# A change to a kernel

A Trainium2 kernel in raw Bass. Each change is traced through the code before it is run; then its result is given, and at the end why.

## The inputs

From the reference program:

~~~python
D_MODEL = 1024
BATCH = 1
SEQ = 512
DEPTH = 2
CTX_LEN = 256
GRID_W = 64
N_EVEN = (DEPTH + 1) // 2
N_ODD = DEPTH // 2
EPS = 1e-6
N_MOD = 6
D_FF = 4 * D_MODEL
C_HYENA = D_MODEL // 2
HYENA_ORDER = 2
HYENA_SHORT_W = 3
N_BANDS = 16
FILTER_EMB = 1 + 2 * N_BANDS
FILTER_HIDDEN = 64
DECAY_MIN = math.log(100.0) / 1.5
DECAY_MAX = math.log(100.0) / 0.3
DIFF_HEAD_DIM = 64
DIFF_V_DIM = 2 * DIFF_HEAD_DIM
DIFF_HEADS = (D_MODEL // 2) // DIFF_V_DIM
C_DIFF = DIFF_HEADS * DIFF_V_DIM
QK_WIDTH = DIFF_HEADS * 2 * DIFF_HEAD_DIM
HY_WIDTH = 3 * C_HYENA
D_EVEN_IN = HY_WIDTH + 2 * QK_WIDTH + C_DIFF
EVEN_SPLITS = (HY_WIDTH, HY_WIDTH + QK_WIDTH, HY_WIDTH + 2 * QK_WIDTH)
KV_START = HY_WIDTH + QK_WIDTH
ROPE_AXIS = DIFF_HEAD_DIM // 2
ROPE_BASE = 10000.0
Q_BLOCK = 128
D_RNN = 1280
RG_BLOCKS = 16
RG_BS = D_RNN // RG_BLOCKS
RG_CONV_W = 4
RG_CONV_LEFT = 2
RG_C = 8.0
kernel_name = 'hybrid_hyena_diffattn_rglru_dit'
~~~

The reference program's inputs, by name, type and shape:

~~~text
x: float32 [1, 512, 1024]
c: float32 [1, 1024]
ctx: float32 [1, 256, 1024]
c_ctx: float32 [1024]
ada_w: float32 [2, 1024, 6144]
ada_b: float32 [2, 6144]
norm1_g: float32 [2, 1024]
norm2_g: float32 [2, 1024]
mlp_w1: float32 [2, 1024, 4096]
mlp_w2: float32 [2, 4096, 1024]
final_g: float32 [1024]
ev_w_in: float32 [1, 1024, 3072]
ev_w_out: float32 [1, 1024, 1024]
hy_short_w: float32 [1, 3, 1536]
hy_short_b: float32 [1, 1536]
hy_f_w1: float32 [1, 33, 64]
hy_f_b1: float32 [1, 64]
hy_f_w2: float32 [1, 64, 64]
hy_f_b2: float32 [1, 64]
hy_f_w3: float32 [1, 64, 2048]
hy_f_b3: float32 [1, 2048]
hy_f_freq: float32 [1, 64]
hy_f_decay: float32 [1, 2, 2, 512]
hy_bias: float32 [1, 2, 512]
df_lq1: float32 [1, 64]
df_lk1: float32 [1, 64]
df_lq2: float32 [1, 64]
df_lk2: float32 [1, 64]
df_subln_g: float32 [1, 128]
od_w_in: float32 [1, 1024, 2560]
od_w_out: float32 [1, 1280, 1024]
rg_conv_w: float32 [1, 4, 1280]
rg_conv_b: float32 [1, 1280]
rg_wa: float32 [1, 2, 16, 80, 80]
rg_ba: float32 [1, 2, 1280]
rg_wx: float32 [1, 2, 16, 80, 80]
rg_bx: float32 [1, 2, 1280]
rg_lam: float32 [1, 2, 1280]
~~~

## The kernel

This version passes the check below. Parts that the changes do not touch are left out, as marked.

~~~python
import math
from contextlib import ExitStack
import numpy as np
import concourse.bass as bass
from concourse import mybir
F32 = mybir.dt.float32
F32R = mybir.dt.float32r
ALU = mybir.AluOpType
ACT = mybir.ActivationFunctionType
AX = mybir.AxisListType
P = 128
D = 1024
KT = D // P
LAT, CTX = 512, 256
TOK = LAT + CTX
TT = TOK // P
LT, CT = LAT // P, CTX // P
EPS = 1e-6
CH = 512
CHT = CH // P
HEADS = 4
HD = 64
DFF = 4096
DR = 1280
RT = DR // P
RB = 80
NCHUNK = 4
WCOLS = 256
RING = 4
LAM_INIT = 0.8 - 0.6 * math.exp(-0.3 * 0)
ADA_BLOCKS = 6 * D // WCOLS
EVIN_COLS = (0, 1, 10, 11, 2, 3, 4, 5, 6, 7, 8, 9)
B_ADA0 = 0
B_EVIN = B_ADA0 + ADA_BLOCKS
B_EVOUT = B_EVIN + 12
B_MLP0 = B_EVOUT + 4
B_ODIN = B_MLP0 + 32
B_ODOUT = B_ODIN + 10
B_MLP1 = B_ODOUT + 8
BLOCKS = B_MLP1 + 32
U_EVIN = 0
U_EVOUT = U_EVIN + 24
U_MLP0 = U_EVOUT + 8
U_ODIN = U_MLP0 + 64
U_ODOUT = U_ODIN + 20
U_MLP1 = U_ODOUT + 8
ADA_PER_CHUNK = ADA_BLOCKS // NCHUNK
ADA_LOAD = (1, 4, 6, 8, 12, 14)
ADA_AFTER = (1, 3, 5, 9, 11, 13)
TILES = {}
_order = []
for _name, _n, _by in (("xt", KT, "a"), ("khat", 24, "a"), ("hyv", 4, "d"), ("v", 4, "a"), ("hyx", 8, "d"), ("qk", 8, "a"),
                       ("inv0", 4, "d"), ("inv1", 4, "d"), ("wout", KT, "d"),
                       ("mlp0", 0, "")):
    TILES[_name] = len(_order)
    _order += [_by] * _n
_order += (["a"] * 8 + ["d"] * 8) * NCHUNK
for _name, _n, _by in (("g", RT, "a"), ("x", RT, "d"), ("gates", 40, "a"), ("odout", KT, "d"), ("mlp1", 0, "")):
    TILES[_name] = len(_order)
    _order += [_by] * _n
_order += (["a"] * 8 + ["d"] * 8) * NCHUNK
TILES["out"] = len(_order)
_order += ["a"] * LT
UNIT_TILE = ([TILES["hyv"] + _j for _j in range(24)] + [TILES["wout"] + _j for _j in range(8)]
             + [TILES["mlp0"] + _j for _j in range(64)] + [TILES["g"] + _j for _j in range(20)]
             + [TILES["odout"] + _j for _j in range(8)] + [TILES["mlp1"] + _j for _j in range(64)])
LAST_UNIT = {}
for _b, _u, _n, _per in ((B_EVIN, U_EVIN, 12, 2), (B_EVOUT, U_EVOUT, 4, 2), (B_MLP0, U_MLP0, 32, 2),
                         (B_ODIN, U_ODIN, 10, 2), (B_ODOUT, U_ODOUT, 8, 1), (B_MLP1, U_MLP1, 32, 2)):
    for _j in range(_n):
        LAST_UNIT[_b + _j] = _u + _per * (_j + 1) - 1
FREED = []
_count = {"a": 0, "d": 0}
for _by in _order:
    _count[_by] += 1
    FREED.append((_by, _count[_by]))
ROWS = [
    [("ada_b0", 48), ("ada_b1", 48), ("c", 8), ("c_ctx", 8)],
    [("norm1_0", 8), ("norm1_1", 8), ("norm2_0", 8), ("norm2_1", 8), ("final", 8), ("short_w", 36), ("short_b", 12),
     ("subln", 1)],
    [("conv_w", 40), ("conv_b", 10), ("ba", 20), ("bx", 20), ("lam", 20)],
]
COL = {}
for _i, _rows in enumerate(ROWS):
    _at = 0
    for _name, _n in _rows:
        COL[_name] = (_i, _at, _n)
        _at += _n
CHUNK_T = 5
RECTS = []
PAIRS = []
for _b in range(8):
    _cuts = sorted({RB * _b, RB * (_b + 1)} | {128 * k for k in range(6) if RB * _b < 128 * k < RB * (_b + 1)})
    _parts = list(zip(_cuts[:-1], _cuts[1:]))
    for _r in _parts:
        for _c in _parts:
            RECTS.append((_b, _r[0], _r[1], _c[0], _c[1]))
            _pair = (_c[0] // 128, _r[0] // 128)
            if _pair not in PAIRS:
                PAIRS.append(_pair)
PAIRS.sort()
NP_ = len(PAIRS)
GATE_TILES = [(ch, d, m) for ch in range(2) for d in range(2) for m in range(CHUNK_T)]
GROUPS = [GATE_TILES[a:a + n] for q in range(4) for a, n in ((5 * q, 3), (5 * q + 3, 2))]
def constants():
    out = {}
    feats = []
    for n in (LAT, CTX):
        t = np.arange(n, dtype=np.float64) / n
        ang = 2.0 * np.pi * t[:, None] * np.arange(1, 17)
        feats.append(np.concatenate([t[:, None], np.cos(ang), np.sin(ang)], -1))
    out["k_feats"] = np.concatenate(feats, 0).T
    for n, s in ((LAT, "lat"), (CTX, "ctx")):
        t = np.arange(n)[:, None].astype(np.float64)
        k = np.arange(n)[None, :].astype(np.float64)
        whole = np.pi * t * (2 * k + 1) / (2 * n)
        half = np.pi * (2 * t + 1) * (2 * k + 1) / (4 * n)
        out["k_fil_" + s] = np.stack([np.cos(whole), np.sin(whole)]).reshape(2, n // P, P, n)
        out["k_con_" + s] = np.stack([np.cos(half), np.sin(half)]).reshape(2, n // P, P, n)
    out["k_negt"] = -np.concatenate([np.arange(LAT) / LAT, np.arange(CTX) / CTX]).reshape(TT, P).T
    freqs = 10000.0 ** (-np.arange(0, 32, 2) / 32.0)
    tok = np.arange(LAT)
    pos = {0: tok // 64, 1: tok % 64}
    cos, sin, swap = np.zeros((P, LAT)), np.zeros((P, LAT)), np.zeros((P, P))
    for r in range(P):
        d = r % 64
        ang = pos[d // 32] * freqs[d % 16]
        first = d % 32 < 16
        cos[r] = np.cos(ang)
        sin[r] = -np.sin(ang) if first else np.sin(ang)
        swap[r + 16 if first else r - 16, r] = 1.0
    out["k_cos"], out["k_sin"], out["k_swap"], out["k_ident"] = cos, sin, swap, np.eye(P)
    return {n: np.ascontiguousarray(a.astype(np.float32)) for n, a in out.items()}
def backbone(nc, A, out):
    C = {n: A[n] for n in A if n.startswith("k_")}
    with ExitStack() as ctx:
        def sb(name, shape, at=ctx, dt=F32):
            return at.enter_context(nc.sbuf_tensor(name, shape, dt))
        def sem(name):
            return ctx.enter_context(nc.semaphore(name))
        XT = sb("XT", [P, KT, TOK])
        ring = sb("ring", [P, RING, KT * WCOLS])
        ident = sb("ident", [P, P])
        ones = sb("ones", [P, P])
        cols = sb("cols", [P, 3, P])
        silu_c = sb("silu_c", [P, KT, 2])
        mods = sb("mod", [P, 2, 48, 2])
        sc_n = sb("sc_n", [P, 2, 2, KT, 2])
        rs = sb("rs", [P, TOK])
        tmpA = sb("tmpA", [P, 2, TOK])
        tmpB = sb("tmpB", [P, 2, TOK])
        lams = sb("lams", [P, 4])
        spl = sb("spl", [P, 8, 20])
        gbias = sb("gbias", [P, 2, 20])
        acc = ctx.enter_context(nc.psum_tensor("acc", [P, 2, 1024], F32))
        M = ctx.enter_context(nc.psum_tensor("M", [P, 4, 512], F32))
        Mf = M[:, :, :].rearrange("p a b -> p (a b)")
        with ExitStack() as s:
# ... lines 159 to 174 left out
            KS = 4
            kst = sb("kst", [P, KS, CH], s)
            aacc0 = sb("aacc0", [P, 2, WCOLS], s)
            arow = sb("arow", [2, WCOLS], s)
            with ExitStack() as s2:
                xin = sb("xin", [P, TT, D], s2)
            with ExitStack() as s2:
                hsum = sb("hsum", [P, TT, CH], s2)
                hdif = sb("hdif", [P, TT, CH], s2)
        with ExitStack() as s:
            vt = sb("vt", [P, TT, CH], s)
            qk = sb("qk", [P, 8, TOK], s)
            V = sb("V", [P, TT, CH], s)
            with ExitStack() as s2:
                xn = sb("xn", [P, 2, KT, TOK], s2, F32R)
                ws_e = sb("ws_e", [P, 2, 2, KT * P], s2, F32R)
# ... lines 191 to 194 left out
            with ExitStack() as s2:
                osb = sb("osb", [P, HEADS, TOK], s2)
                E = sb("E", [P, 4, TOK], s2)
# ... lines 198 to 205 left out
        with ExitStack() as s:
# ... lines 207 to 209 left out
            KR = 2
# ... lines 211 to 213 left out
            Y = sb("Y", [P, 2, TT, CH], s)
            Z = sb("Z", [P, 4, TOK], s)
            sb("keep_stats", [P, 4 * 48], s)
            x12 = sb("x12", [P, 8, TOK], s)
        with ExitStack() as s:
            mixr = sb("mixr", [P, 2, KT, TOK], s, F32R)
            sb("keep_osb2", [P, HEADS, TOK], s)
            ws_o = sb("ws_o", [P, 2, 2, KT * P], s, F32R)
        with ExitStack() as s:
            xm = sb("xm", [P, 2, KT, TOK], s, F32R)
            hT = sb("hT", [P, 2, 8, TOK], s, F32R)
# ... lines 225 to 227 left out
        with ExitStack() as s:
            gel = sb("gel", [P, RT, LAT], s)
            xc = sb("xc", [P, RT, TOK], s)
            with ExitStack() as s2:
                xo = sb("xo", [P, 2, KT, TOK], s2, F32R)
                ws_d = sb("ws_d", [P, 2, 2, KT * P], s2, F32R)
            with ExitStack() as s2:
                WG = sb("WG", [P, 2, 2, NP_, P], s2)
# ... lines 236 to 240 left out
                hctx = sb("hctx", [P, CTX], s2)
        with ExitStack() as s:
            sb("keep_gel", [P, RT, LAT], s)
            gelr = sb("gelr", [P, 2, RT, LAT], s, F32R)
            ws_g = sb("ws_g", [P, 2, 2, RT * P], s, F32R)
        with ExitStack() as s:
            xf = sb("xf", [P, KT, LAT], s)
            ot = sb("ot", [P, 2, D], s)
        def unit_raw(u):
            b = next(b for b in sorted(LAST_UNIT) if LAST_UNIT[b] >= u)
            if B_ODOUT <= b < B_MLP1:
                return b, ring2[:, b % RING, 0:RT * P].rearrange("p (k n) -> p k n", k=RT)
            m = 1 if LAST_UNIT[b] == u else 0
            return b, ring[:, b % RING, :].rearrange("p (k n) -> p k n", k=KT)[:, :, m * P:(m + 1) * P]
        ring2 = ring
        def unit_ws(u):
            for first, w in ((U_MLP1, ws_m), (U_ODOUT, ws_g), (U_ODIN, ws_d), (U_MLP0, ws_m), (U_EVOUT, ws_o),
                             (U_EVIN, ws_e)):
                if u >= first:
                    return w
        khat = nc.dram_tensor("khat", (2, TT, P, 2, CH), F32, kind="Internal").ap()
        wgd = nc.dram_tensor("wgd", (2, P, 2, 2, NP_, P), F32, kind="Internal").ap()
        x12d = nc.dram_tensor("x12d", (8, P, TOK), F32, kind="Internal").ap()
# ... lines 264 to 367 left out
        def col(name, m=0):
            i, at, _ = COL[name]
            return cols[:, i, at + m:at + m + 1]
        def colrange(name, a, n):
            i, at, _ = COL[name]
            return cols[:, i, at + a:at + a + n]
        def stream_ready(i, k):
            return (hl_ready, 4 * i + k // 2 + 1) if k % 2 == 0 else (lo_dve, 4 * i + k // 2 + 1)
        def mix_ready(i, k):
            return (mix_lo, 4 * i + k // 2 + 1) if k % 2 == 0 else (mlo_dve, 4 * i + k // 2 + 1)
        def lat_ctx(both):
            return ((0, 0, LAT), (1, LAT, TOK)) if both else ((0, 0, LAT),)
        block = ctx.enter_context(nc.Block())
        @block.sync
        def _(sp):
            def load_block(b, src, i=None, per=0):
                old = b - RING
                if old >= B_EVIN:
                    need = LAST_UNIT[old] + 1
                    sp.wait_ge(wl_ready, need if i is None else i * per + need)
                elif old >= 0:
                    sp.wait_ge(ada_used[old % 2], old // 2 + 1)
                _, kt, n = src.shape
                dst = ring[:, b % RING, 0:kt * n].rearrange("p (k n) -> p k n", k=kt)
                sp.dma_start(dst, src).then_inc(w_in[b % RING], 16)
            def view(w, c0, n=WCOLS, k0=0, kt=KT):
                return w[k0:k0 + kt * P, c0:c0 + n].rearrange("(k p) n -> p k n", p=P)
# ... lines 395 to 449 left out
            def mlp_stream(b0, layer):
                if layer:
                    sp.wait_ge(wl_ready, U_MLP1)
                w1, w2 = A["mlp_w1"][layer], A["mlp_w2"][layer]
                w1c = w1.rearrange("(k p) (c n) -> c p k n", p=P, n=WCOLS)
                w2c = w2.rearrange("(c k p) n -> c p k n", p=P, k=KT)
                with sp.Fori(0, NCHUNK) as i:
                    for j in range(4):
                        load_block(b0 + j, w1c[bass.ds(i * 4 + j, 1)].rearrange("c p k n -> p (c k) n"), i, 16)
# ... lines 459 to 478 left out
        def _(pe):
            def claim(n, i=None, per=0):
                if n >= 2:
                    by, k = FREED[n - 2]
                    pe.wait_ge(acc_free[by], k if i is None else i * per + k)
            def arrived(b):
                pe.wait_ge(w_in[b % RING], 16 * (b // RING + 1))
            def split(u, i=None, per=0):
                pe.wait_ge(wl_ready, u + 1 if i is None else i * per + u + 1)
            def project(n, u, rhs, kt=KT, both=True, ready=None):
                s = n % 2
                w = unit_ws(u)
                for k in range(kt):
                    if ready is not None:
                        pe.wait_ge(*ready(k))
                    for _, a, z in lat_ctx(both):
                        for x, (hw, hx) in enumerate(((0, 0), (0, 1), (1, 0))):
                            last = pe.matmul(acc[:, s, a:z], w[:, u % 2, hw, k * P:(k + 1) * P], rhs[:, hx, k, a:z],
                                             start=(k == 0 and x == 0), stop=(k == kt - 1 and x == 2))
                return last
# ... lines 499 to 510 left out
            def sum_squares(passes, both=True):
                pe.wait_ge(sq_added, KT * passes)
                for _, a, z in lat_ctx(both):
                    last = pe.matmul(Mf[:, a:z], ones[:, :], rs[:, a:z], start=True, stop=True)
                last.then_inc(ss_full, 1)
# ... lines 516 to 524 left out
            def ada_columns(j, src, i=None):
                for m in range(2):
                    for c in range(2):
                        at = 4 * j + 2 * m + c
                        if i is not None:
                            at = i * (4 * ADA_PER_CHUNK) + at
                        last = pe.matmul(M[:, 3, bass.ds(at, 1)] if i is not None else M[:, 3, at:at + 1],
                                         src[:, c, m * P:(m + 1) * P], ones[:, 0:1], start=True, stop=True)
                return last
            def ada_pair(x):
                b = 2 * x + 1
                arrived(b)
                if x >= 1:
                    pe.wait_ge(arow_ready, x)
                for k in range(KT):
                    last = pe.matmul(M[0:2, 2, 0:WCOLS], silu_c[:, k, :], ring[:, b % RING, k * WCOLS:(k + 1) * WCOLS],
                                     start=(k == 0), stop=(k == KT - 1))
                last.then_inc(ada_used[1], 1)
            def ada_finish(x):
                pe.wait_ge(arow_ready, x + 1)
                for m in range(2):
                    at = 4 * (2 * x + 1) + 2 * m
                    last = pe.transpose(M[:, 3, at:at + 2], arow[0:2, m * P:(m + 1) * P], ident[0:2, 0:2])
                last.then_inc(arow_turned, 1)
                pe.wait_ge(ada_sum, x + 1)
                ada_columns(2 * x, aacc0).then_inc(ada_full, 1)
# ... lines 551 to 581 left out
            def to_time_major(src, n0):
                for t in range(TT):
                    if t >= 2:
                        pe.wait_ge(vt_ready, n0 + t - 1)
                    for c in range(CHT):
                        last = pe.transpose(M[:, t % 2, c * P:(c + 1) * P], src[:, c, t * P:(t + 1) * P], ident[:, :])
                    last.then_inc(vt_full, 1)
            def swapped(j):
                pe.wait_ge(qk_ready, j + 1)
                if j >= 2:
                    pe.wait_ge(rope_done, j - 1)
                pe.matmul(M[:, j % 2, :], swap[:, :], qk[:, j, 0:LAT], start=True, stop=True).then_inc(swap_full, 1)
# ... lines 594 to 615 left out
            def scores(u):
                h, t = units[u]
                for j in range(2):
                    g = 2 * u + j
                    if g >= 2:
                        pe.wait_ge(exp_done, g - 1)
                    q = qk[64 * j:64 * j + 64, h, t * P:(t + 1) * P]
                    for _, a, z in (lat_ctx(True) if t < LT else ((1, LAT, TOK),)):
                        last = pe.matmul(acc[:, j, a:z], q, qk[64 * j:64 * j + 64, 4 + h, a:z], start=True, stop=True)
                    last.then_inc(s_full, 1)
            def flip(u):
                h, t = units[u]
                pe.wait_ge(a_ready, u + 1)
                if u >= 1:
                    pe.wait_ge(at_ready, u)
                for k in range(0 if t < LT else LT, TT):
                    last = pe.transpose(Mf[:, 1024 + k * P:1024 + (k + 1) * P], Am[:, u % 2, k * P:(k + 1) * P], ident[:, :])
                last.then_inc(at_full, 1)
# ... lines 634 to 645 left out
            def head_squares(h):
                pe.wait_ge(osq_ready, h + 1)
                for _, a, z in lat_ctx(True):
                    last = pe.matmul(Mf[:, a:z], ones[:, :], tmpA[:, h % 2, a:z], start=True, stop=True)
                last.then_inc(oss_full, 1)
# ... lines 651 to 688 left out
            for j in range(KT):
# ... lines 690 to 692 left out
                project(n, U_EVOUT + j, mixr, ready=(lambda k: mix_ready(0, k)) if j == 0 else None
                        ).then_inc(acc_full, 1)
            def mlp(u0, n0, layer, both):
                h0 = 32 * layer
                ada = 0
                with pe.Fori(0, NCHUNK) as i:
                    for j in range(16):
                        split(u0 + j, i, 16)
                        claim(n0 + j, i, 8)
                        ready = (lambda k: (h2_ready, i * 8 + h0 + k + 1)) if j == 8 else None
                        if j == 0:
                            ready = lambda k: stream_ready(1 + 2 * layer, k)
                        project(n0 + j, u0 + j, xm if j < 8 else hT, both=both, ready=ready).then_inc(acc_full, 1)
                        if layer == 0 and j - 2 in ADA_AFTER:
                            pe.wait_ge(ada_sum, i * ADA_PER_CHUNK + ADA_BLOCKS // 2 + ada + 1)
                            ada_columns(ada, aacc1, i).then_inc(ada1_summed, 1)
                            ada += 1
            sum_squares(2)
            mlp(U_MLP0, TILES["mlp0"], 0, True)
            sum_squares(6)
            for j in range(2 * RT):
# ... lines 714 to 740 left out
            sum_squares(7, both=False)
            mlp(U_MLP1, TILES["mlp1"], 1, False)
            sum_squares(11, both=False)
            pe.wait_ge(hi_ready, 5 * KT)
# ... lines 745 to 751 left out
        def _(act):
            chain = [0]
            def link(ins):
                chain[0] += 1
                ins.then_inc(act_chain, 1)
                act.wait_ge(act_chain, chain[0])
            def full(n, i=None, per=0):
                act.wait_ge(acc_full, n + 1 if i is None else i * per + n + 1)
# ... lines 760 to 775 left out
            act.activation(lams[:, 0:2], lams[:, 0:2], ACT.Exp).then_inc(lam_exp, 1)
            def hi_unit(u, i=None, per=0):
                b, raw = unit_raw(u)
                w = unit_ws(u)
                kt = RT if w is ws_g else KT
                k = 16 * (b // RING + 1)
                act.wait_ge(w_in[b % RING], k if i is None else i * 32 + k)
                if u >= 2:
                    old = UNIT_TILE[u - 2] + 1
                    act.wait_ge(acc_full, old if i is None else i * 16 + old)
                act.activation(w[:, u % 2, 0, 0:kt * P].rearrange("p (k n) -> p k n", k=kt), raw, ACT.Copy
                               ).then_inc(wh_ready, 1)
# ... lines 788 to 805 left out
                    if m % 2 == 0:
                        x = kn // 2
                        act.wait_ge(ada_used[1], x + 1)
                        if x >= 1:
                            act.wait_ge(arow_turned, x)
                        act.activation(arow[:, :], M[0:2, 2, 0:WCOLS], ACT.Copy).then_inc(arow_ready, 1)
                    kn += 1
            def root(i, both=True):
                w = TOK if both else LAT
                act.wait_ge(ms_ready, i + 1)
                act.activation(rs[:, 0:w], rs[:, 0:w], ACT.Sqrt).then_inc(rms_ready, 1)
            def upper(i, dst, layer, which, both=True, final=False):
                w = TOK if both else LAT
                shift = 24 * which
                for k in range(KT):
                    act.wait_ge(xr_ready, i * KT + k + 1)
                    if final:
                        act.activation(dst[:, k, 0:w], tmpA[:, k % 2, 0:w], ACT.Copy, scale=col("final", k)
                                       ).then_inc(hi_ready, 1)
                        continue
                    for c, a, z in lat_ctx(both):
                        last = act.activation(dst[:, 0, k, a:z], tmpA[:, k % 2, a:z], ACT.Identity,
                                              scale=sc_n[:, layer, which, k, c:c + 1],
                                              bias=mods[:, layer, shift + k, c:c + 1])
                    last.then_inc(hi_ready, 1)
            for i in range(KS):
                act.wait_ge(kst_out[i], 16 * (24 // KS))
            act.wait_ge(h_sumdif, 2 * TT)
            act.wait_ge(mod_ready, 1)
            act.wait_ge(acc_free["a"], FREED[TILES["khat"] + 23][1])
            hi_unit(U_EVIN)
            hi_unit(U_EVIN + 1)
            upper(0, xn, 0, 0)
            def take_turned_channels(dst, n0):
                for t in range(TT):
                    act.wait_ge(vt_full, n0 + t + 1)
                    act.activation(dst[:, t, :], M[:, t % 2, :], ACT.Copy).then_inc(vt_ready, 1)
            for j in range(24):
                n = TILES["hyv"] + j
                full(n)
                if j < 4 or 8 <= j < 16:
                    tap = j if j < 4 else j - 4
                    if 8 <= j < 12:
                        act.wait_ge(vt_ready, TT)
                    if 12 <= j < 16:
                        act.wait_ge(x_out[j % 4], 16)
                    act.activation(stg[:, j % 4, :], acc[:, n % 2, 0:TOK], ACT.Identity,
                                   scale=col("short_w", 12 + tap), bias=col("short_b", tap)).then_inc(u_mid, 1)
                elif j < 8:
                    act.activation(qk[:, j - 4, :], acc[:, n % 2, 0:TOK], ACT.Copy).then_inc(acc_free["a"], 1)
                else:
                    if j == 16:
                        act.wait_ge(vt_ready, 2 * TT)
                    act.activation(qk[:, j - 16, :], acc[:, n % 2, 0:TOK], ACT.Copy).then_inc(qk_ready, 1)
                    act.wait_ge(qk_ready, j - 15)
                    act.sem_inc(acc_free["a"], 1)
                if j + 2 < 24:
                    hi_unit(U_EVIN + j + 2)
                if j == 5:
                    take_turned_channels(vt, 0)
                if j == 9:
                    take_turned_channels(V, TT)
            act.wait_ge(rope_done, 8)
            def exps(u):
                for j in range(2):
                    g = 2 * u + j
                    a = 0 if u % TT < LT else LAT
                    act.wait_ge(nmx_ready, g + 1)
                    if g >= 4:
                        act.wait_ge(a_ready, (g - 4) // 2 + 1)
                    act.activation(E[:, g % 4, a:TOK], acc[:, j, a:TOK], ACT.Exp, bias=nmx[:, g:g + 1],
                                   scale=HD ** -0.5, accum_out=sm[:, g:g + 1]).then_inc(exp_done, 1)
            def take_turned(u):
                h, t = divmod(u, TT)
                k0 = 0 if t < LT else LT
                act.wait_ge(at_full, u + 1)
                if t == 0 and h >= 1:
                    act.wait_ge(o_full, h)
                src = Mf[:, 1024 + k0 * P:1024 + TOK].rearrange("p (k q) -> p k q", q=P)
                act.activation(aT[:, k0:TT, t * P:(t + 1) * P], src, ACT.Copy).then_inc(at_ready, 1)
            def head_root(h):
                act.wait_ge(oms_ready, h + 1)
                act.activation(rs[:, :], rs[:, :], ACT.Sqrt).then_inc(orms_ready, 1)
            for u in range(HEADS * TT + 1):
                if u < HEADS * TT:
                    exps(u)
                if u >= 1:
                    take_turned(u - 1)
                    if (u - 1) % TT == TT - 1:
                        h = (u - 1) // TT
                        act.wait_ge(o_full, h + 1)
                        act.activation(osb[:, h, :], Mf[:, 0:TOK], ACT.Copy).then_inc(o_copied, 1)
                        act.wait_ge(o_copied, h + 1)
                        act.activation(tmpA[:, h % 2, :], osb[:, h, :], ACT.Square).then_inc(osq_ready, 1)
                if u > TT and u % TT == 2:
                    head_root(u // TT - 1)
            head_root(HEADS - 1)
            take_turned_channels(vt, 2 * TT)
            act.wait_ge(acc_full, TILES["inv1"] + 4)
            for k in range(HEADS):
                act.wait_ge(acc_free["d"], FREED[TILES["inv1"] + k][1])
                act.activation(mixr[:, 0, k, :], Z[:, k, :], ACT.Copy).then_inc(mix_hi, 1)
            act.wait_ge(on_ready, HEADS)
            for k in range(HEADS):
                act.activation(mixr[:, 0, 4 + k, :], osb[:, k, :], ACT.Copy).then_inc(mix_hi, 1)
            for j in range(KT):
                hi_unit(U_EVOUT + j)
            def mlp(n0, r0, both):
                w = TOK if both else LAT
                u0 = U_MLP0 if both else U_MLP1
                with act.Fori(0, NCHUNK) as i:
                    hi_unit(u0, i)
                    hi_unit(u0 + 1, i)
                    for j in range(8):
                        full(n0 + j, i, 16)
                        if j >= 2:
                            act.wait_ge(h2_ready, i * 8 + r0 + j - 1)
                        act.activation(tmpA[:, j % 2, 0:w], acc[:, (n0 + j) % 2, 0:w], ACT.Relu).then_inc(rl_ready, 1)
                        act.wait_ge(rl_ready, i * 8 + r0 + j + 1)
                        act.sem_inc(acc_free["a"], 1)
                        act.activation(hT[:, 0, j, 0:w], tmpA[:, j % 2, 0:w], ACT.Square).then_inc(h_ready, 1)
                        hi_unit(u0 + j + 2, i)
                    for j in range(10, 16):
                        hi_unit(u0 + j, i)
            root(1)
            upper(1, xm, 0, 1)
            mlp(TILES["mlp0"], 0, True)
            hi_unit(U_ODIN)
            hi_unit(U_ODIN + 1)
            root(2)
            act.wait_ge(mod_ready, 2)
            upper(2, xo, 1, 0)
            for j in range(2 * RT):
                n = TILES["g"] + j
                full(n)
                if j < RT:
                    act.activation(gel[:, j, :], acc[:, n % 2, 0:LAT], ACT.Gelu_apprx_tanh
                                   ).then_inc(acc_free["a"], 1)
                else:
                    act.activation(xc[:, j - RT, :], acc[:, n % 2, 0:TOK], ACT.Identity,
                                   scale=col("conv_w", RT + j), bias=col("conv_b", j - RT)).then_inc(u_mid, 1)
                if j + 2 < 2 * RT:
                    hi_unit(U_ODIN + j + 2)
            n = TILES["gates"]
            for group in GROUPS:
                for ch, d, m in group:
                    x = GATE_TILES.index((ch, d, m))
                    v = d * RT + CHUNK_T * ch + m
                    if x >= CHUNK_T:
                        act.wait_ge(hh_ready, x - CHUNK_T + 1)
                    for dst, bias in ((Rg, 0), (Ig, 1)):
                        full(n)
                        act.activation(dst[:, x % CHUNK_T, :], acc[:, n % 2, 0:TOK], ACT.Tanh, scale=0.5,
                                       bias=gbias[:, bias, v:v + 1]).then_inc(acc_free["a"], 1)
                        n += 1
                    act.wait_ge(acc_free["a"], FREED[n - 1][1])
                    r = Rg[:, x % CHUNK_T, :]
                    act.activation(Tg[:, x % CHUNK_T, :], r, ACT.Tanh, scale=spl[:, 6, v:v + 1],
                                   bias=spl[:, 6, v:v + 1]).then_inc(tg_ready, 1)
                    if x >= 2:
                        act.wait_ge(bsq_ready, x - 1)
                    act.activation(a2[:, x % 2, :], r, ACT.Exp, scale=spl[:, 7, v:v + 1], bias=spl[:, 7, v:v + 1]
                                   ).then_inc(sig_ready, 1)
                    act.activation(r, r, ACT.Exp, scale=spl[:, 5, v:v + 1], bias=spl[:, 5, v:v + 1]
                                   ).then_inc(a_gate, 1)
                for ch, d, m in group:
                    x = GATE_TILES.index((ch, d, m))
                    act.wait_ge(bsq_ready, x + 1)
                    act.activation(Tg[:, x % CHUNK_T, :], Tg[:, x % CHUNK_T, :], ACT.Sqrt, scale=0.25
                                   ).then_inc(b_root, 1)
            for k in range(RT):
                act.wait_ge(hh_ready, 4 * CHUNK_T)
                act.wait_ge(yo_ready, RT)
                act.activation(gelr[:, 0, k, :], gel[:, k, :], ACT.Copy).then_inc(mix_hi, 1)
            for j in range(KT):
                hi_unit(U_ODOUT + j)
            root(3, both=False)
            upper(3, xm, 1, 1, both=False)
            mlp(TILES["mlp1"], 32, False)
            root(4, both=False)
            upper(4, xf, 1, 0, both=False, final=True)
            for t in range(LT):
                n = TILES["out"] + t
                full(n)
                if t >= 2:
                    act.wait_ge(ot_sent[t % 2], 16 * (t // 2))
                act.activation(ot[:, t % 2, :], acc[:, n % 2, :], ACT.Copy).then_inc(out_ready, 1)
                act.wait_ge(out_ready, t + 1)
                act.sem_inc(acc_free["a"], 1)
        @block.vector
        def _(dve):
            chain = [0]
            def link(ins):
                chain[0] += 1
                ins.then_inc(dve_chain, 1)
                dve.wait_ge(dve_chain, chain[0])
            def full(n, i=None, per=0):
                dve.wait_ge(acc_full, n + 1 if i is None else i * per + n + 1)
            dve.memset(ones[:, :], 1.0)
            dve.memset(h2aug[64:65, :], 1.0).then_inc(ones_set, 1)
            dve.wait_ge(cols_t, 1)
            for i in range(3):
                n = sum(x[1] for x in ROWS[i])
                last = dve.tensor_copy(cols[:, i, 0:n], M[:, 0, i * P:i * P + n])
            last.then_inc(cols_ready, 1)
            dve.wait_ge(cols_ready, 1)
            def squares(p, k, both=True, i=None):
                w = TOK if both else LAT
                def at(value, per):
                    return value if i is None else i * per + value
                if k == 0:
                    if p:
                        dve.wait_ge(sq_added, at(8 * p, 8))
                    dve.tensor_tensor(rs[:, 0:w], XT[:, 0, 0:w], XT[:, 0, 0:w], ALU.mult).then_inc(sq_added, 1)
                else:
                    dve.tensor_tensor(tmpB[:, k % 2, 0:w], XT[:, k, 0:w], XT[:, k, 0:w], ALU.mult).then_inc(sq_mul, 1)
                    dve.wait_ge(sq_mul, at(7 * p + k, 7))
                    dve.wait_ge(sq_added, at(8 * p + k, 8))
                    dve.tensor_tensor(rs[:, 0:w], rs[:, 0:w], tmpB[:, k % 2, 0:w], ALU.add).then_inc(sq_added, 1)
            def root(i, both=True):
                w = TOK if both else LAT
                dve.wait_ge(ss_full, i + 1)
                dve.tensor_scalar(rs[:, 0:w], Mf[:, 0:w], 1.0 / D, EPS, ALU.mult, ALU.add).then_inc(ms_ready, 1)
                dve.wait_ge(rms_ready, i + 1)
                link(dve.reciprocal(rs[:, 0:w], rs[:, 0:w]))
            for k in range(KT):
                dve.wait_ge(acc_free["a"], FREED[TILES["xt"] + k][1])
                squares(0, k)
            MAGIC = 1.5 * 2.0 ** 23
            C1 = 6.28125
            C2 = float(np.float32(np.round((2 * math.pi - C1) * 2 ** 21) / 2 ** 21))
            C3 = float(np.float32(2 * math.pi - C1 - C2))
            PI = float(np.nextafter(np.float32(math.pi), np.float32(0)))
            dve.wait_ge(ld_fil, 16 * 13)
            link(dve.scalar_tensor_tensor(decay[:, :], decay[:, :], -1.0, decay[:, :], ALU.mult, ALU.max))
            for i in range(2):
                dve.wait_ge(hid_mm, i + 1)
                if i == 1:
                    dve.wait_ge(hid_act, 1)
                x, kk = hid[:, 1, :], hid[:, 2, :]
                link(dve.tensor_scalar(x, Mf[0:64, 0:TOK], fvec[:, i:i + 1], fvec[:, 2:3], ALU.add, ALU.mult))
                link(dve.tensor_scalar(kk, x, 1.0 / (2 * math.pi), MAGIC, ALU.mult, ALU.add))
                link(dve.tensor_scalar(kk, kk, MAGIC, None, ALU.subtract))
                for cc in (C1, C2, C3):
                    link(dve.scalar_tensor_tensor(x, kk, -cc, x, ALU.mult, ALU.add))
                dve.tensor_scalar(x, x, PI, -PI, ALU.min, ALU.max).then_inc(hid_arg, 1)
            root(0)
            lam = colrange("lam", 0, 20)
            dve.scalar_tensor_tensor(spl[:, 0, :], lam, -1.0, lam, ALU.mult, ALU.max).then_inc(sp_in, 1)
            dve.wait_ge(sp_exp, 1)
            link(dve.tensor_scalar(spl[:, 2, :], spl[:, 1, :], 2.0, None, ALU.add))
            link(dve.reciprocal(spl[:, 3, :], spl[:, 2, :]))
            link(dve.tensor_tensor(spl[:, 1, :], spl[:, 1, :], spl[:, 3, :], ALU.mult))
            link(dve.tensor_tensor(spl[:, 2, :], spl[:, 1, :], spl[:, 1, :], ALU.mult))
            link(dve.memset(spl[:, 3, :], 1.0 / 21))
            for m in range(19, 0, -2):
                link(dve.tensor_tensor(spl[:, 3, :], spl[:, 3, :], spl[:, 2, :], ALU.mult))
                link(dve.tensor_scalar(spl[:, 3, :], spl[:, 3, :], 1.0 / m, None, ALU.add))
            link(dve.scalar_tensor_tensor(spl[:, 3, :], spl[:, 3, :], 2.0, spl[:, 1, :], ALU.mult, ALU.mult))
            link(dve.tensor_scalar(spl[:, 4, :], lam, -1.0, 0.0, ALU.mult, ALU.max))
            link(dve.tensor_tensor(spl[:, 4, :], spl[:, 4, :], spl[:, 3, :], ALU.add))
            link(dve.tensor_scalar(spl[:, 5, :], spl[:, 4, :], -4.0, None, ALU.mult))
            link(dve.tensor_scalar(spl[:, 6, :], spl[:, 4, :], 4.0, None, ALU.mult))
            link(dve.tensor_scalar(spl[:, 7, :], spl[:, 4, :], -8.0, None, ALU.mult))
            link(dve.tensor_scalar(gbias[:, 0, :], colrange("ba", 0, 20), 0.5, None, ALU.mult))
            link(dve.tensor_scalar(gbias[:, 1, :], colrange("bx", 0, 20), 0.5, None, ALU.mult))
            dve.wait_ge(ld_lam, 64)
            for i in range(2):
                link(dve.tensor_tensor(lamt[:, 2 * i, :], lamt[:, 2 * i, :], lamt[:, 2 * i + 1, :], ALU.mult))
                link(dve.tensor_reduce(lams[:, i:i + 1], lamt[:, 2 * i, :], AX.X, ALU.add))
            dve.sem_inc(lam_arg, 1)
            dve.wait_ge(lam_exp, 1)
            link(dve.tensor_tensor(lams[:, 2:3], lams[:, 1:2], lams[:, 0:1], ALU.subtract))
            link(dve.tensor_scalar(lams[:, 2:3], lams[:, 2:3], -LAM_INIT, None, ALU.add))
            dve.tensor_scalar(lams[:, 3:4], col("subln"), 1.0 - LAM_INIT, None, ALU.mult).then_inc(sp_ready, 1)
            def modulation(l):
                src = M[:, 3, 0:96].rearrange("p (m c) -> p m c", c=2)
                for c in range(2):
                    last = dve.tensor_tensor(mods[:, l, :, c], src[:, :, c], colrange(f"ada_b{l}", 0, 48), ALU.add)
                link(last)
                for which, m0 in ((0, 8), (1, 32)):
                    for c in range(2):
                        last = dve.scalar_tensor_tensor(sc_n[:, l, which, :, c], mods[:, l, m0:m0 + 8, c], 1.0,
                                                        colrange(f"norm{which + 1}_{l}", 0, 8), ALU.add, ALU.mult)
                last.then_inc(mod_ready, 1)
            def ada_products(w, dst, step, then):
                for k in range(KT):
                    for c in range(2):
# ... lines 1094 to 1129 left out
            def lower(i, k, dst, both):
                w = TOK if both else LAT
                dve.wait_ge(hi_ready, i * KT + k + 1)
                dve.tensor_tensor(dst[:, 1, k, 0:w], tmpB[:, k % 2, 0:w], dst[:, 0, k, 0:w].bitcast(F32),
                                  ALU.subtract).then_inc(lo_dve, 1)
# ... lines 1135 to 1154 left out
            def i_full(i):
                return i * KT
# ... lines 1157 to 1186 left out
            def head_mean(h):
                dve.wait_ge(oss_full, h + 1)
                if h >= 1:
                    dve.wait_ge(on_ready, h)
                dve.tensor_scalar(rs[:, :], Mf[:, 0:TOK], 1.0 / P, EPS, ALU.mult, ALU.add).then_inc(oms_ready, 1)
            def head_norm(h):
                dve.wait_ge(orms_ready, h + 1)
                link(dve.reciprocal(rs[:, :], rs[:, :]))
                link(dve.tensor_tensor(osb[:, h, :], osb[:, h, :], rs[:, :], ALU.mult))
                dve.tensor_scalar(osb[:, h, :], osb[:, h, :], lams[:, 3:4], None, ALU.mult).then_inc(on_ready, 1)
# ... lines 1197 to 1244 left out
            def residual(n, m, layer, gate, both, i=None):
                full(n, i, 16)
                for c, a, z in lat_ctx(both):
                    last = dve.scalar_tensor_tensor(XT[:, m, a:z], acc[:, n % 2, a:z], mods[:, layer, gate + m, c:c + 1],
                                                    XT[:, m, a:z], ALU.mult, ALU.add)
                last.then_inc(acc_free["d"], 1)
            def mlp(n0, layer, both):
                by, k = FREED[n0 - 1]
                w = TOK if both else LAT
                h0 = 32 * layer
                with dve.Fori(0, NCHUNK) as i:
                    dve.wait_ge(acc_free["d"], i * 8 + k)
                    ada = 0
                    for j in range(16):
                        if j < 8:
                            dve.wait_ge(rl_ready, i * 8 + h0 + j + 1)
                            dve.wait_ge(*stream_ready(1 + 2 * layer, KT - 2))
                            dve.wait_ge(*stream_ready(1 + 2 * layer, KT - 1))
                            dve.wait_ge(sq_added, i * 8 + 8 * (7 if layer else 2))
                            dve.wait_ge(h_ready, i * 8 + h0 + j + 1)
                            step = i * 16 + 2 * j + 1 + hsteps[0]
                            dve.tensor_tensor(tmpB[:, j % 2, 0:w], tmpA[:, j % 2, 0:w], tmpA[:, j % 2, 0:w], ALU.mult
                                              ).then_inc(h_steps, 1)
                            dve.wait_ge(h_steps, step)
                            dve.tensor_tensor(hT[:, 1, j, 0:w], tmpB[:, j % 2, 0:w],
                                              hT[:, 0, j, 0:w].bitcast(F32), ALU.subtract).then_inc(h2_ready, 1)
                            dve.wait_ge(h2_ready, i * 8 + h0 + j + 1)
                            dve.sem_inc(h_steps, 1)
                        else:
                            residual(n0 + j, j - 8, layer, 40, both, i)
                            dve.wait_ge(acc_free["d"], i * 8 + FREED[n0 + j][1])
                            squares(7 if layer else 2, j - 8, both, i)
                        if layer == 0 and j in ADA_AFTER:
                            dve.wait_ge(ada_in, i * (16 * ADA_PER_CHUNK) + 16 * (ada + 1))
                            if ada >= 1:
                                dve.wait_ge(ada1_summed, i * ADA_PER_CHUNK + ada)
                            else:
                                dve.wait_ge(ada1_summed, i * ADA_PER_CHUNK)
                            base = ada * (KT - 1)
                            def step(ins, k, i=i, base=base):
                                ins.then_inc(ada_steps, 1)
                                dve.wait_ge(ada_steps, i * (ADA_PER_CHUNK * (KT - 1)) + base + k + 1)
                            ada_products(araw[:, :], aacc1, step, ada_sum)
                            dve.wait_ge(ada_sum, i * ADA_PER_CHUNK + ADA_BLOCKS // 2 + ada + 1)
                            dve.sem_inc(ada_used[0], 1)
                            ada += 1
                hsteps[0] += 64
            def mix_lower(i, k, src, dst):
                dve.wait_ge(mix_hi, 8 * i + k + 1)
                dve.tensor_tensor(dst[:, 1, k, :], src, dst[:, 0, k, :].bitcast(F32), ALU.subtract
                                  ).then_inc(mlo_dve, 1)
            for k in range(1, KT, 2):
                mix_lower(0, k, Z[:, k, :] if k < 4 else osb[:, k - 4, :], mixr)
            hsteps = [0]
            for m in range(KT):
                residual(TILES["wout"] + m, m, 0, 16, True)
                dve.wait_ge(acc_free["d"], FREED[TILES["wout"] + m][1])
                squares(1, m)
            root(1)
            dve.wait_ge(acc_full, TILES["wout"] + KT)
            stream(1, xm, 0, 1)
            mlp(TILES["mlp0"], 0, True)
            dve.wait_ge(ada1_summed, ADA_BLOCKS)
            modulation(1)
            dve.wait_ge(mod_ready, 2)
            root(2)
            stream(2, xo, 1, 0)
            for j in range(RT):
                taps(TILES["x"] + j, xc[:, j, :], 12 + j + 1, "conv_w", RT, j, 2, 4)
            for group in GROUPS:
                for ch, d, m in group:
                    x = GATE_TILES.index((ch, d, m))
                    s = x % CHUNK_T
                    dve.wait_ge(sig_ready, x + 1)
                    dve.scalar_tensor_tensor(Tg[:, s, :], a2[:, x % 2, :], 1.0, Tg[:, s, :], ALU.add, ALU.mult
                                             ).then_inc(bsq_ready, 1)
                    link(dve.scalar_tensor_tensor(Ig[:, s, :], Ig[:, s, :], 1.0, xc[:, CHUNK_T * ch + m, :],
                                                  ALU.add, ALU.mult))
                for ch, d, m in group:
                    x = GATE_TILES.index((ch, d, m))
                    s = x % CHUNK_T
                    t = CHUNK_T * ch + m
                    dve.wait_ge(b_root, x + 1)
                    dve.wait_ge(a_gate, x + 1)
                    link(dve.tensor_tensor(Ig[:, s, :], Ig[:, s, :], Tg[:, s, :], ALU.mult))
                    if d == 0:
                        link(dve.tensor_tensor_scan(hctx[:, :], Rg[:, s, LAT:TOK], Ig[:, s, LAT:TOK], 0.0,
                                                    ALU.mult, ALU.add))
                        dve.tensor_tensor_scan(hs[:, m, :], Rg[:, s, 0:LAT], Ig[:, s, 0:LAT],
                                               hctx[:, CTX - 1:CTX], ALU.mult, ALU.add).then_inc(hh_ready, 1)
                        dve.wait_ge(hh_ready, x + 1)
                    else:
                        link(dve.tensor_tensor_scan(hctx[:, ::-1], Rg[:, s, LAT:TOK][:, ::-1],
                                                    Ig[:, s, LAT:TOK][:, ::-1], 0.0, ALU.mult, ALU.add))
                        link(dve.tensor_tensor_scan(Tg[:, s, 0:LAT][:, ::-1], Rg[:, s, 0:LAT][:, ::-1],
                                                    Ig[:, s, 0:LAT][:, ::-1], hctx[:, 0:1], ALU.mult, ALU.add))
                        dve.tensor_tensor(hs[:, m, :], hs[:, m, :], Tg[:, s, 0:LAT], ALU.add).then_inc(hh_ready, 1)
                        dve.wait_ge(hh_ready, x + 1)
                        dve.tensor_tensor(gel[:, t, :], gel[:, t, :], hs[:, m, :], ALU.mult).then_inc(yo_ready, 1)
                        dve.wait_ge(yo_ready, CHUNK_T * ch + m + 1)
            for k in range(1, RT, 2):
                mix_lower(1, k, gel[:, k, :], gelr)
            for m in range(KT):
                residual(TILES["odout"] + m, m, 1, 16, False)
                dve.wait_ge(acc_free["d"], FREED[TILES["odout"] + m][1])
                squares(6, m, both=False)
            root(3, both=False)
            dve.wait_ge(acc_full, TILES["odout"] + KT)
            stream(3, xm, 1, 1, both=False)
            mlp(TILES["mlp1"], 1, False)
            root(4, both=False)
            stream(4, xf, 1, 0, both=False, final=True)
        @block.gpsimd
        def _(pool):
            def lo_unit(u, i=None):
                _, raw = unit_raw(u)
                w = unit_ws(u)
                kt = RT if w is ws_g else KT
                pool.wait_ge(wh_ready, u + 1 if i is None else i * 16 + u + 1)
                hi = w[:, u % 2, 0, 0:kt * P].rearrange("p (k n) -> p k n", k=kt)
                lo = w[:, u % 2, 1, 0:kt * P].rearrange("p (k n) -> p k n", k=kt)
                pool.tensor_tensor(lo, raw, hi.bitcast(F32), ALU.subtract).then_inc(wl_ready, 1)
            def lo_stream(i, dst, both=True):
                w = TOK if both else LAT
                for k in range(0, KT, 2):
                    pool.wait_ge(hi_ready, i * KT + k + 1)
                    pool.wait_ge(y_full, i * KT + k + 1)
                    pool.tensor_tensor(dst[:, 1, k, 0:w], tmpB[:, k % 2, 0:w], dst[:, 0, k, 0:w].bitcast(F32),
                                       ALU.subtract).then_inc(hl_ready, 1)
            for n in range(24):
                o, r = divmod(n, 12)
                f, part = divmod(r, 2)
                pool.wait_ge(kst_ready, n + 1)
                pool.dma_start(khat[o, f, :, part, :], kst[:, n % KS, :]).then_inc(kst_out[n % KS], 16)
            lo_unit(U_EVIN)
            lo_unit(U_EVIN + 1)
            lo_stream(0, xn)
            for j in range(2, 24):
                lo_unit(U_EVIN + j)
            pool.wait_ge(acc_full, TILES["qk"] + 8)
            pool.wait_ge(rope_done, 8)
            pool.memset(zero[:, :], 0.0).then_inc(wg_zero, 1)
            pool.wait_ge(wg_zero, 1)
            for ch in range(2):
                pool.dma_start(wgd[ch].rearrange("p d g n c -> p (d g n c)").rearrange("p (a b) -> p a b", a=4),
                               zero[:, :].rearrange("p (a b) -> p a b", a=1).broadcast_to([P, 4, NP_ * P])
                               ).then_inc(wg_built, 16)
            pool.wait_ge(wg_built, 32)
            for ch in range(2):
                for g, w in enumerate((A["rg_wa"], A["rg_wx"])):
                    for b, r0, r1, c0, c1 in RECTS:
                        p = PAIRS.index((c0 // P, r0 // P))
                        src = w[0, :, 8 * ch + b, r0 - RB * b:r1 - RB * b, c0 - RB * b:c1 - RB * b]
                        dst = wgd[ch, r0 % P:r0 % P + r1 - r0, :, g, p, c0 % P:c0 % P + c1 - c0]
                        pool.dma_start(dst, src.rearrange("d r c -> r d c")).then_inc(wg_built, 16)
            for k in range(0, KT, 2):
                pool.wait_ge(mix_hi, k + 1)
                src = Z[:, k, :] if k < 4 else osb[:, k - 4, :]
                pool.tensor_tensor(mixr[:, 1, k, :], src, mixr[:, 0, k, :].bitcast(F32), ALU.subtract
                                   ).then_inc(mix_lo, 1)
            for j in range(KT):
                lo_unit(U_EVOUT + j)
            lo_stream(1, xm)
            adas = A["ada_w"][1].rearrange("(k p) (c n) -> c p k n", p=P, n=WCOLS)
            with pool.Fori(0, NCHUNK) as i:
                for j in range(16):
                    lo_unit(U_MLP0 + j, i)
                    if j in ADA_LOAD:
                        x = ADA_LOAD.index(j)
                        pool.wait_ge(ada_used[0], i * ADA_PER_CHUNK + ADA_BLOCKS // 2 + x)
                        pool.dma_start(araw[:, :].rearrange("p (k n) -> p k n", k=KT),
                                       adas[bass.ds(i * ADA_PER_CHUNK + x, 1)].rearrange("c p k n -> p (c k) n")
                                       ).then_inc(ada_in, 16)
            pool.wait_ge(wl_ready, U_ODIN)
            pool.wait_ge(acc_full, TILES["g"])
            pool.wait_ge(ada_used[0], NCHUNK * ADA_PER_CHUNK + ADA_BLOCKS // 2)
            lo_unit(U_ODIN)
            lo_unit(U_ODIN + 1)
            lo_stream(2, xo)
            for j in range(2, 2 * RT):
                lo_unit(U_ODIN + j)
            for k in range(0, RT, 2):
                pool.wait_ge(mix_hi, KT + k + 1)
                pool.tensor_tensor(gelr[:, 1, k, :], gel[:, k, :], gelr[:, 0, k, :].bitcast(F32), ALU.subtract
                                   ).then_inc(mix_lo, 1)
            for j in range(KT):
                lo_unit(U_ODOUT + j)
            lo_stream(3, xm, both=False)
            with pool.Fori(0, NCHUNK) as i:
                for j in range(16):
                    lo_unit(U_MLP1 + j, i)
_OUT = (1, LAT, D)
def kernel(**inputs):
    import concourse.bacc as _bacc
    from concourse.bass_utils import run_bass_kernel_spmd as _run
    nc = _bacc.Bacc("TRN2", target_bir_lowering=False, num_devices=1)
    arrays, aps = {}, {}
    for name, a in {**inputs, **constants()}.items():
        a = np.ascontiguousarray(a)
        arrays[f"in_{name}"] = a
        aps[name] = nc.dram_tensor(f"in_{name}", a.shape, mybir.dt.from_np(a.dtype), kind="ExternalInput").ap()
    out = nc.dram_tensor("out_0", _OUT, F32, kind="ExternalOutput").ap()
    backbone(nc, aps, out)
    r = _run(nc, [arrays], core_ids=[0])
    return r.results[0]["out_0"]
~~~

## The check

Each version is built for the chip and then run in the instruction-level simulator with its race detector on. The run must end, and the outputs must be finite and agree with the reference within bounds. A version can fail by a data race, a semaphore race, a deadlock, NaN or inf, wrong values, a read of memory that it has not written, or a refusal by the build. The simulator fills memory that was never written with NaN and refuses most reads of bytes that still belong to an earlier tile. The race detector takes semaphore waits and drains, with what follows from them, as order. Queue order serves between TensorE's matmuls and transposes, except in the row-tile case below; on another engine it does not order a compute instruction's write after an earlier compute instruction's read, whatever the distance. It also counts as data races, when nothing orders them, two engines on one PSUM bank and 32-partition quadrant, reads included; two matmuls from different row tiles of one tiling mode into one bank and quadrant; and two Pool instructions in which different Q7 cores both read or both write the same 16 partitions, the cores being counted from each operand's start partition. A wait on an engine's compute instruction covers its earlier compute instructions. Most reads of SBUF or PSUM bytes last written under another tensor's name are refused, padding included.

## Change 1, to the kernel above

~~~diff
--- before.py
+++ after.py
@@ -913,9 +913,7 @@
             def mlp(n0, r0, both):
                 w = TOK if both else LAT
                 u0 = U_MLP0 if both else U_MLP1
-                with act.Fori(0, NCHUNK) as i:
-                    hi_unit(u0, i)
-                    hi_unit(u0 + 1, i)
+                def chunk(i):
                     for j in range(8):
                         full(n0 + j, i, 16)
                         if j >= 2:
@@ -927,7 +925,14 @@
                         hi_unit(u0 + j + 2, i)
                     for j in range(10, 16):
                         hi_unit(u0 + j, i)
+                with act.Fori(0, NCHUNK - 1) as i:
+                    chunk(i)
+                    hi_unit(u0 + 16, i)
+                    hi_unit(u0 + 17, i)
+                chunk(NCHUNK - 1)
             root(1)
+            hi_unit(U_MLP0)
+            hi_unit(U_MLP0 + 1)
             upper(1, xm, 0, 1)
             mlp(TILES["mlp0"], 0, True)
             hi_unit(U_ODIN)
@@ -980,6 +985,8 @@
             for j in range(KT):
                 hi_unit(U_ODOUT + j)
             root(3, both=False)
+            hi_unit(U_MLP1)
+            hi_unit(U_MLP1 + 1)
             upper(3, xm, 1, 1, both=False)
             mlp(TILES["mlp1"], 32, False)
             root(4, both=False)
@@ -1404,10 +1411,12 @@
                                    ).then_inc(mix_lo, 1)
             for j in range(KT):
                 lo_unit(U_EVOUT + j)
+            lo_unit(U_MLP0)
+            lo_unit(U_MLP0 + 1)
             lo_stream(1, xm)
             adas = A["ada_w"][1].rearrange("(k p) (c n) -> c p k n", p=P, n=WCOLS)
-            with pool.Fori(0, NCHUNK) as i:
-                for j in range(16):
+            def mlp0_units(i, to):
+                for j in range(2, to):
                     lo_unit(U_MLP0 + j, i)
                     if j in ADA_LOAD:
                         x = ADA_LOAD.index(j)
@@ -1415,6 +1424,9 @@
                         pool.dma_start(araw[:, :].rearrange("p (k n) -> p k n", k=KT),
                                        adas[bass.ds(i * ADA_PER_CHUNK + x, 1)].rearrange("c p k n -> p (c k) n")
                                        ).then_inc(ada_in, 16)
+            with pool.Fori(0, NCHUNK - 1) as i:
+                mlp0_units(i, 18)
+            mlp0_units(NCHUNK - 1, 16)
             pool.wait_ge(wl_ready, U_ODIN)
             pool.wait_ge(acc_full, TILES["g"])
             pool.wait_ge(ada_used[0], NCHUNK * ADA_PER_CHUNK + ADA_BLOCKS // 2)
@@ -1429,10 +1441,14 @@
                                    ).then_inc(mix_lo, 1)
             for j in range(KT):
                 lo_unit(U_ODOUT + j)
+            lo_unit(U_MLP1)
+            lo_unit(U_MLP1 + 1)
             lo_stream(3, xm, both=False)
-            with pool.Fori(0, NCHUNK) as i:
-                for j in range(16):
+            with pool.Fori(0, NCHUNK - 1) as i:
+                for j in range(2, 18):
                     lo_unit(U_MLP1 + j, i)
+            for j in range(2, 16):
+                lo_unit(U_MLP1 + j, NCHUNK - 1)
 _OUT = (1, LAT, D)
 def kernel(**inputs):
     import concourse.bacc as _bacc
~~~

### Trace

1. The hunks in order.
 - ACT `mlp`: the two leading `hi_unit` calls leave the loop. `chunk(i)` holds the rest. The loop makes NCHUNK-1 trips, each ending in `hi_unit(u0 + 16, i)` and `hi_unit(u0 + 17, i)`, then `chunk(NCHUNK - 1)` runs. Touches `ws_m`, `ring`, `w_in`, `acc_full`, `wh_ready`.
 - ACT after `root(1)`: units U_MLP0 and +1 are rounded before `upper(1, xm, 0, 1)`.
 - ACT after `root(3, both=False)`: the same for U_MLP1.
 - Pool before `lo_stream(1, xm)`: `lo_unit` of U_MLP0 and +1. Touches `ws_m` half 1 and `wl_ready`.
 - Pool MLP0 loop: becomes `mlp0_units(i, to)` with `for j in range(2, to)`, three trips to 18, then one trip to 16. It carries the `araw` load, `ada_used[0]` and `ada_in`.
 - Pool before `lo_stream(3, ...)`, and the MLP1 loop: the same shift, without ada loads.

2. Do the carried-over ACT units wait on the right counts? B_ADA0=0, B_EVIN=24, B_EVOUT=36, B_MLP0=40. `hi_unit(u0 + 16, i)` belongs to block 48, slot 0, `k = 16 * (48 // 4 + 1)` = 208, plus 32i. Before the change, unit 0 of trip i+1 had block 40, slot 0, 176 + 32(i+1) = 208 + 32i. Equal. The tile wait is UNIT_TILE[u0+14]+1 = mlp0+15, plus 16i. The old form was wout+6+1+16(i+1), and mlp0 = wout+8, giving mlp0+15+16i. Equal. Slot `u % 2` keeps its parity. For MLP1, B_MLP1 = 90: block 98, slot 2, 16·25 = 400 + 32i, against 368 + 32(i+1) = 400 + 32i.

3. Trip coverage on ACT. First trip: units 2..9 in the j loop, 10..15, then 16, 17. Trip 1 is the same with i=1, and trip 2 hands over units 0 and 1 of chunk 3. `chunk(3)` receives a plain integer and makes units 2..15. With the two hoisted units that is 2 + 3·16 + 14 = 64, so `wh_ready` keeps its total.

4. Can the hoisted `hi_unit(U_MLP0)` overwrite bytes still in use, since `ws_m` may lie over `mixr` or `ws_o`? Its own tile wait is `acc_full` at wout+7, which by itself leaves the eighth projection open. But `root(1)` precedes it: `act.wait_ge(ms_ready, i + 1)` needs 2, DVE gives that after `ss_full` 2, PE gives that after `pe.wait_ge(sq_added, KT * passes)` = 16, and the last of those adds follows the residual of tile wout+7, which waited for that projection. So all reads of `mixr` and `ws_o` are over. The copies and subtractions feeding `mixr` precede those matmuls through `mix_ready`. The line `root(1)` before the hoist closes this. For MLP1, `root(3)` and `sum_squares(7, both=False)` give the same chain after the odout tiles.

5. Does the hoist create a cycle ahead of `upper`? Block 40 needs its slot free of block 36: `wl_ready` at LAST_UNIT[36]+1 = U_EVOUT+2, given by Pool earlier in its queue. `upper(1)` is not needed for that load. The ring load for layer 1 begins after `wl_ready` U_MLP1, which comes from `lo_unit(U_ODOUT + 7)`, before the new Pool calls. The part of `mlp_stream` for w2 is left out, so nothing is built on it.

6. Pool order against ACT. Pool: `lo_unit(U_MLP0)`, `lo_unit(U_MLP0 + 1)`, `lo_stream(1, xm)`. The first waits `wh_ready` U_MLP0+1, which ACT gives before `upper(1)`. The stream then waits `hi_ready`. The orders agree, and each `pool.tensor_tensor` still waits on its ACT producer. In the loop, `lo_unit(U_MLP0 + 16, i)` waits i·16+U_MLP0+17, which equals the old (i+1)·16+U_MLP0+1. The unit counts are again 2 + 48 + 14 = 64.

7. Do the ada loads survive in the Pool loop? The constant is `ADA_LOAD = (1, 4, 6, 8, 12, 14)`, and the load sits under `if j in ADA_LOAD`. The new range is 2..17 (2..15 at the last trip). j=1 is never visited, and 16 and 17 are not in the tuple. The hoisted `lo_unit(U_MLP0 + 1)` carries no load. So x = ADA_LOAD.index(1) = 0 is issued in no chunk: five loads a chunk instead of six.

8. Follow trip 0. DVE: `ada = 0`, j=0 passes its work, at j=1 `1 in ADA_AFTER` holds, and it runs `dve.wait_ge(ada_in, 0 + 16 * (0 + 1))`, which is 16. Pool: units 2 and 3, then j=4 with x=1: `pool.wait_ge(ada_used[0], i * ADA_PER_CHUNK + ADA_BLOCKS // 2 + x)` = 0+12+1 = 13. What stands in `ada_used[0]`? Layer 0 uses even blocks for index 0, 12 of them, and the last Pool wait of the phase is 24+12 = 36 with DVE giving 24 in the loop, so it starts at 12. The thirteenth comes from `dve.sem_inc(ada_used[0], 1)`, which stands behind the very wait on `ada_in` 16. Pool waits for 13, DVE for 16, and neither is given elsewhere in the printed code.

9. Does the conclusion hang on the unseen prologue? If `ada_used[0]` stood higher, `ada_in` would still gather only 4·5·16 = 320 in this phase, while DVE's last wait is 3·96+96 = 384. Some DVE wait would fail to be met unless unseen lines added 64, and the passing code's `araw` reads would then have run ahead of their loads. The direct cycle of step 8 is the plain reading.

10. What stops with it? PE at j=3 waits `ada_sum` for 13 (`j - 2 in ADA_AFTER`, i=0, ada=0), never given. ACT stops when its `h2_ready` or `acc_full` waits outrun DVE and PE. SP stops with the ring full. MLP1 has no ada loads, so its shift is sound but never reached.

11. Weighing. No race or wrong value is found ahead of MLP0: the riskiest early write, `ws_m` over the former phase, is ordered by `root(1)`. The lost j=1 load is certain on every schedule and met in the first trip of the MLP0 loop. No instruction reads `araw` unloaded, because the DVE wait stands before `ada_products`. The forecast is that the run stalls in layer 0's MLP, with DVE on `ada_in` and Pool on `ada_used[0]`.

Verdict before the run: it deadlocks (chance of passing: 2 in 100).

### Result

The version deadlocked.

~~~text
DeadlockException: Deadlock detected!
simulate(): machine quiescent with 5 timeline(s) still parked — deadlock:
  Core 0: DVE waits for PL, PL waits for DVE.
  The program has branches, so an instruction said to be still to come may never run.
  Core 0: DVE is stuck at I-9358 (RegisterAlu, just before kernel.py:1103): ada_in (Sem108) is 0 and must be >= 16. PL I-10978 (DMACopy, kernel.py:1424) would add 16, but comes 1 instruction after I-11396, where PL is stuck; 9 more instructions would add to it.
  Core 0: PL is stuck at I-11396 (FusedRegOps, just before kernel.py:1424): ada_used_dve (Sem106) is 12 and must be >= 13. DVE I-9402 (EventSemaphore, just after kernel.py:1105) would add 1, but comes 25 instructions after I-9358, where DVE is stuck; 5 more instructions would add to it.
  Core 0: ACT is stuck at I-6881 (EventSemaphore, just before kernel.py:921): acc_full (Sem131) is 76 and must be >= 77. PE I-3223 (Matmult, kernel.py:496) adds 1 on each pass of its loop, and PE is stuck in that loop at I-11354; 103 more instructions would add to it.
  Core 0: PE is stuck at I-11354 (FusedRegOps, just before kernel.py:531): ada_sum (Sem109) is 12 and must be >= 13. DVE I-9398 (TensorScalarPtr, kernel.py:1105) would add 1, but comes 23 instructions after I-9358, where DVE is stuck; 5 more instructions would add to it.
  Core 0: SP is stuck at I-11340 (FusedRegOps, just before kernel.py:392): wl_ready (Sem105) is 37 and must be >= 38. PL I-10956 (TensorTensor, kernel.py:1373) adds 1 on each pass of its loop, and PL is stuck in that loop at I-11396; 89 more instructions would add to it.
~~~

## Why change 1 failed

Another version passed the same check. Against the failing version:

~~~diff
--- before.py
+++ after.py
@@ -45,7 +45,7 @@
 U_ODOUT = U_ODIN + 20
 U_MLP1 = U_ODOUT + 8
 ADA_PER_CHUNK = ADA_BLOCKS // NCHUNK
-ADA_LOAD = (1, 4, 6, 8, 12, 14)
+ADA_LOAD = (2, 4, 6, 8, 12, 14)
 ADA_AFTER = (1, 3, 5, 9, 11, 13)
 TILES = {}
 _order = []
@@ -930,9 +930,9 @@
                     hi_unit(u0 + 16, i)
                     hi_unit(u0 + 17, i)
                 chunk(NCHUNK - 1)
-            root(1)
             hi_unit(U_MLP0)
             hi_unit(U_MLP0 + 1)
+            root(1)
             upper(1, xm, 0, 1)
             mlp(TILES["mlp0"], 0, True)
             hi_unit(U_ODIN)
@@ -984,9 +984,9 @@
                 act.activation(gelr[:, 0, k, :], gel[:, k, :], ACT.Copy).then_inc(mix_hi, 1)
             for j in range(KT):
                 hi_unit(U_ODOUT + j)
-            root(3, both=False)
             hi_unit(U_MLP1)
             hi_unit(U_MLP1 + 1)
+            root(3, both=False)
             upper(3, xm, 1, 1, both=False)
             mlp(TILES["mlp1"], 32, False)
             root(4, both=False)
~~~

The rule comes from the code: a load is issued only when the loop index hits a member of `ADA_LOAD = (1, 4, 6, 8, 12, 14)`. The change makes Pool's loop `for j in range(2, to)` and turns unit 1 into a bare `lo_unit(U_MLP0 + 1)`. So `if j in ADA_LOAD` never sees j=1, and the load with x=0 is issued in no chunk. The message agrees: ten instructions would still add to `ada_in`, five in the loop body and five in the last chunk.

In the first trip DVE reaches j=1, which is in `ADA_AFTER`, and waits for `ada_in` 16 while it stands at 0. Pool makes units 2, 3 and 4 (`wl_ready` 32+5 = 37), then wants x=1, which waits for `ada_used[0]` 0+12+1 = 13. It stands at 12, and the thirteenth increment sits behind DVE's wait. PE, ACT and SP then park behind these two.

In the kernel before the change, `range(16)` visited j=1. The repair's first member, 2, lies inside the new range. x=0 then waits for 12, already met, and unit 2 does not need DVE's j=1 work. That is a cure. A chip would hang too: the Trainium skill's hang guide names unsatisfiable semaphore waits as a cause, and this cycle is in the program on every schedule. Not run on a chip.

The trace in hindsight. The forecast was right. Step 7 found the dropped load and step 8 closed the cycle with the exact values 16, 12 and 13. 

The result settles the starting value that step 8 inferred: `ada_used_dve` is 12, so step 9's fallback is not needed. It confirms step 10's wait of PE for `ada_sum` 13, and of its two candidates for ACT it picks `acc_full`: 76 against 77, with mlp0 = 72 and four tiles done. SP waits for `wl_ready` 38.

Step 4 rested on the left-out placement of `ws_m`. The passing version puts the hoisted units before `root(1)`, so that order was not needed to pass. Step 5 left w2 loading open, and the passing version runs it.

To carry over. When a loop's range is shifted or units are hoisted out of it, check every table of indices that the body tests with `in`: each member must still be visited, or its side action, here a DMA that another engine waits for, is lost.
